# A change to a kernel

A Trainium2 kernel in raw Bass. Each change is traced through the code before it is run; then its result is given, and at the end why.

## The inputs

From the reference program:

~~~python
D_MODEL = 1024
BATCH = 1
SEQ = 512
DEPTH = 1
NSA_HEADS = 8
NSA_KV_GROUPS = 2
NSA_HEAD_DIM = 64
CMP_BLOCK = 32
CMP_STRIDE = 16
CMP_HIDDEN = 128
SEL_BLOCK = 64
SEL_TOPK = 8
WINDOW = 512
Q_BLOCK = 128
GLA_HEADS = 4
GLA_DK = 64
GLA_DV = 128
GLA_CHUNK = 64
GLA_LOWRANK = 16
GLA_TAU = 16.0
D_FF = 2816
EPS = 1e-6
NEG_INF = -1e30
FORCE = 1e9
NSA_Q_W = NSA_HEADS * NSA_HEAD_DIM
NSA_KV_W = NSA_KV_GROUPS * NSA_HEAD_DIM
GLA_K_W = GLA_HEADS * GLA_DK
GLA_V_W = GLA_HEADS * GLA_DV
D_MIX = NSA_Q_W + GLA_V_W
IN_SPLITS = (NSA_Q_W, NSA_KV_W, NSA_KV_W, NSA_KV_W, NSA_KV_W, NSA_KV_W, NSA_KV_W, NSA_HEADS * 3, GLA_K_W, GLA_K_W, GLA_V_W, GLA_V_W, GLA_LOWRANK)
D_IN_PROJ = sum(IN_SPLITS)
D_POOL = D_MODEL
POOL_GROUPS = 4
POOL_GROUP_DIM = D_POOL // POOL_GROUPS
POOL_WINDOWS = (2, 4, 8, 16)
D_MLSTM = D_MODEL
MLSTM_HEADS = 4
HEAD_DIM = D_MLSTM // MLSTM_HEADS
N_DIRS = 2
CONV_WIDTH = 5
CHUNK = 128
N_BRANCHES = 2
NEG_INIT = -1e30
_drawn_inputs = setup_inputs
def setup_inputs(seed=0):
    out = dict(first_inputs(seed))
    for name, value in second_inputs(seed + 1).items():
        if name != "x":
            out[name + "_2"] = value
    return out
def setup_inputs(seed=0):
    import zlib
    import numpy as np
    out = dict(_drawn_inputs(seed))
    spreads = {}
    factors = {'ffn1_norm': 3.915,
     'nsa_pe_k': 64.0,
     'nsa_pe_v': 32.961,
     'gla_norm': 21.793,
     'ffn2_norm': 5.996,
     'conv_qk_b_2': 8.0,
     'b_igate_2': 51.494,
     'nsa_w1_k': 5.354,
     'nsa_w2_k': 5.082}
    for name, (base, spread) in spreads.items():
        noise = np.random.default_rng([zlib.crc32(name.encode()), seed]).standard_normal(out[name].shape)
        drawn = base * np.exp(spread * noise) if base else spread * noise
        out[name] = __import__('jax').numpy.asarray(drawn.astype(out[name].dtype))
    for name, factor in factors.items():
        out[name] = (out[name] * factor).astype(out[name].dtype)
    return out
~~~

## The kernel

This version passes the check below. Parts that the changes do not touch are left out, as marked.

~~~python
from contextlib import ExitStack
import concourse.bass as bass
import numpy as np
from concourse import mybir
F32 = mybir.dt.float32
F32R = mybir.dt.float32r
I32 = mybir.dt.int32
ALU = mybir.AluOpType
ACT = mybir.ActivationFunctionType
AX = mybir.AxisListType
P = 128
T = 512
D = 1024
DC = D // P
TT = T // P
# ... lines 16 to 19 left out
NH, NG, DH = 8, 2, 64
HPG = NH // NG
CMP_BLOCK, CMP_STRIDE, CMP_HID = 32, 16, 128
NCMP = (T - CMP_BLOCK) // CMP_STRIDE + 1
NC32 = NCMP + 1
GH, GDK, GDV, GC = 4, 64, 128, 64
# ... lines 26 to 28 left out
VW = MD + 1
# ... lines 30 to 32 left out
MT_KC, MT_VC, MT_GATE, MT_GK, MT_GQ, MT_Q, MT_VS, MT_VW, MT_KS, MT_KW, MT_GR, MT_GV = (
    0, 1, 2, 3, 5, 7, 11, 12, 13, 14, 15, 19)
MTILES = 23
def kept(t):
    return t if t < MT_Q else t - HPG
RING = 3
POOL_ADDS = 4
PV_BANK = 4
# ... lines 41 to 47 stand in the diff
U_PROJ = U_FFN1 + FFN_UNITS
U_MIXOUT = U_PROJ + MTILES
U_FFN2 = U_MIXOUT + DC
V_UNITS = DC // 2
U_VALUES = (U_FFN2 + FFN_UNITS, U_FFN2 + FFN_UNITS + V_UNITS + 1)
# ... lines 53 to 64 left out
for _name, _width in (("ident", P), ("ones", P), ("eps", 1), ("one", 1), ("dist", T), ("keep", T),
# ... lines 66 to 82 left out
        self.engine, self.sem, self.n, self.offset = engine, sem, 0, 0
# ... lines 84 to 88 left out
        self.offset, self.per, self.first = i * per, per, self.n
# ... lines 90 to 92 left out
def build(nc, dram, out):
    with ExitStack() as ctx:
        def sb(name, shape, dt=F32, scope=ctx):
            return scope.enter_context(nc.sbuf_tensor(name, shape, dt))
        def sem(name):
            return ctx.enter_context(nc.semaphore(name))
        ps = ctx.enter_context(nc.psum_tensor("ps", [P, 8, T], F32))
# ... lines 100 to 121 left out
        ident, ones = c_("ident"), c_("ones")
# ... lines 123 to 131 left out
        mixer = ExitStack()
        own = ExitStack()
        queries = sb("queries", [P, HPG, T], F32, own)
        own.close()
        o_hi = sb("o_hi", [P, HPG, T], F32R, mixer)
        own = ExitStack()
        cbias = sb("cbias", [P, TT * NH * NC32], F32, own)
        own.close()
        o_lo = sb("o_lo", [P, HPG, T], F32R, mixer)
        own = ExitStack()
        w1 = sb("w1", [P, 2, CMP_BLOCK // 2, CMP_HID], F32, own)
        own.close()
        pc_t = sb("pc_t", [P, NH, T], F32, mixer)
        third_t = pc_t[:, 4:4 + NG, :]
        gel_four, pc_t = pc_t[:, NG, 0:NG * HPG * NC32].rearrange("p (g n) -> p g n", g=NG), pc_t[:, 0:NG, :]
        own = ExitStack()
        gtmp = sb("gtmp", [P, 8, T], F32, own)
        own.close()
# ... lines 150 to 155 stand in the diff
        gel = sb("gel", [P, 2, NG * NC32], F32, mixer)
        kc_t = sb("kc_t", [P, NC32], F32, mixer)
# ... lines 158 to 165 stand in the diff
        state = sb("state", [P, 2, 2, GDV], F32, mixer)
        mixer.close()
        second = ExitStack()
        n_hi = sb("n_hi", [P, DC, T], F32R, second)
# ... lines 170 to 206 left out
        prob = scr[:, 0:2 * RING, :]
        def turned(m, g):
            return third_t[:, g, :] if m % 3 == 2 else prob_t[:, 2 * (m % 3) + g, :]
        def tile_(t):
            return proj[:, kept(t), :]
# ... lines 212 to 236 left out
        score_ready, neg_done, exp_done = sem("score_ready"), sem("neg_done"), sem("exp_done")
        prob_done, turn_ready, prob_t_done = sem("prob_done"), sem("turn_ready"), sem("prob_t_done")
        pv_done, oc_done = sem("pv_done"), sem("oc_done")
        o_hi_done, o_lo_done = sem("o_hi_done"), sem("o_lo_done")
# ... lines 241 to 243 left out
        kst_copied, gv_copied = sem("kst_copied"), sem("gv_copied")
        a_ready, a_done, a_used, i_used = sem("a_ready"), sem("a_done"), sem("a_used"), sem("i_used")
        add_ready, state_done = sem("add_ready"), sem("state_done")
        gsq_done, grms_done = sem("gsq_done"), sem("grms_done")
        grstd_done, o_copied, go_scaled = sem("grstd_done"), sem("o_copied"), sem("go_scaled")
        rl_done = sem("rl_done")
# ... lines 250 to 268 left out
        down_done = sem("down_done")
        silu_done = sem("silu_done")
        hid_done, hid_hi_done, hid_lo_done = sem("hid_done"), sem("hid_hi_done"), sem("hid_lo_done")
        x_done = sem("x_done")
# ... lines 273 to 281 stand in the diff
        row_args, row_exp = sem("row_args"), sem("row_exp")
        edge_done, edge_exp = sem("edge_done"), sem("edge_exp")
        tokrow_ready, tokrow_done = sem("tokrow_ready"), sem("tokrow_done")
        ev_done = sem("ev_done")
# ... lines 286 to 335 left out
        def unit(c, per=0, i=0):
# ... lines 337 to 366 left out
        def _(pool):
# ... lines 368 to 382 left out
            for tt in range(TT):
                own = o_tok[:, tt, :].rearrange("p (h d) -> p h d", h=GH)
# ... lines 385 to 392 left out
            for n in range(POOL_ADDS):
                pool.wait_ge(sum_done, n + 1)
                nc.gpsimd.tensor_tensor(sum_piece(n), sum_piece(n), x_piece(n), ALU.add).then_inc(x_out_pool, 1)
        @block.tensor
        def _(pe):
# ... lines 398 to 448 left out
            def spread_columns(bank, columns):
                for q in range(TT):
                    mm = nc.tensor.matmul(ps[:, bank, q * P:(q + 1) * P], columns[:, q:q + 1].to_broadcast([P, P]),
                                          ident, start=True, stop=True)
# ... lines 453 to 575 left out
            def compressed_heads():
                pe.wait_ge(gate_done, 1)
                pe.wait_ge(gel_done, 2 + NG)
# ... lines 579 to 592 left out
            def compressed_scores():
                pe.wait_ge(proj_done, 2 + MT_Q + HPG)
# ... lines 595 to 604 left out
            def turn_values():
                for b, t in enumerate((MT_VS, MT_VW)):
                    pe.wait_ge(proj_done, 2 + t + 1)
                    for tt in range(TT):
                        at = slice(tt * P, (tt + 1) * P)
                        mm = nc.tensor.transpose(ps[:, 4 + b, at], tile_(t)[:, at], ident)
                    mm.then_inc(tok_ready, 1)
            def turn_compressed():
                pe.wait_ge(cprob_done, 1)
                pe.wait_ge(tok_done, 2)
                for g in range(NG):
                    for qt in range(TT):
                        four = c_score[:, qt, g * HPG:(g + 1) * HPG, :].rearrange("p h n -> p (h n)")
                        mm = nc.tensor.transpose(ps[:, 4 + g, qt * P:(qt + 1) * P], four, ident)
                    mm.then_inc(cmp_pe, 1)
            def turn_linear_values(h):
                pe.wait_ge(proj_done, 2 + MT_GV + h + 1)
                for tt in range(TT):
# ... lines 623 to 662 stand in the diff
                                                  pc_t[r, g, :], start=False, stop=True, skip_group_check=True)
# ... lines 664 to 670 stand in the diff
                        mm = nc.tensor.matmul(ps[:, HALF_BANK + half, m * P:(m + 1) * P], k_in[r, m, tok], q_in[r, m, tok],
# ... lines 672 to 679 stand in the diff
                        at = n % 2 * 2 * GDV + m * GDV
                        mm = nc.tensor.matmul(ps[r, ADD_BANK, at:at + GDV],
                                              kst_tok[ck, tt, m * P + half * GDK:m * P + (half + 1) * GDK],
                                              gv_tok[ck, tt, h * GDV:(h + 1) * GDV], start=True, stop=True,
                                              skip_group_check=True)
                    mm.then_inc(add_ready, 1)
                def linear_intra(tt):
                    pe.wait_ge(a_done, tt + 1)
                    for h, m, half in HEADS_OF:
                        at = O_AT + m * P
                        mm = nc.tensor.matmul(ps[:, HALF_BANK + half, at:at + P], intra[:, half, m, :],
                                              gv_tok[:, tt, h * GDV:(h + 1) * GDV], start=(m == 0), stop=False, skip_group_check=True)
                    mm.then_inc(i_used, 1)
                def linear_inter(n):
                    if n:
                        pe.wait_ge(state_done, n)
                        for h, m, half in HEADS_OF:
                            r = slice(half * GDK, (half + 1) * GDK)
                            ck, at = slice(n % 2 * GC, (n % 2 + 1) * GC), O_AT + m * P
                            mm = nc.tensor.matmul(ps[ck, HALF_BANK + half, at:at + P], q_in[r, m, n * GC:(n + 1) * GC],
                                                  state[r, m, n % 2, :], start=False, stop=False,
                                                  skip_group_check=True)
                        mm.then_inc(a_used, 1)
                def linear_turn(tt):
                    pe.wait_ge(go_scaled, tt + 1)
                    if tt == TT - 1:
                        pe.wait_ge(go_done, 1)
                    for h, m, half in HEADS_OF:
# ... lines 708 to 749 stand in the diff
                def __getitem__(self, at):
                    return (self.first if at[1] < HPG else self.second)[at]
            def to_stream(u0, n, hi, lo, ready):
                def two(i, chunks=None):
                    for j in range(2):
                        pe.wait_ge(x_done, DC * n + 2 * i + j - 1)
                        tile_unit(unit(u0 + j, 2, i), 2 + j, hi, lo, chunks if j == 0 else None, first=HPG)
# ... lines 757 to 798 left out
            def mlstm(h, units=True, core=True):
# ... lines 800 to 834 left out
                def step(n):
# ... lines 836 to 967 left out
        def _(act):
            def head(un):
                u, turn, slot = un
                act.wait_ge(raw_full[slot], 16 * (turn + 1))
                act.wait_ge(unit_done, u - 1)
                nc.scalar.activation(w_hi[:, slot, :], w_raw[:, slot, :], ACT.Copy).then_inc(w_hi_done, 1)
# ... lines 974 to 984 left out
            def raw_head(n, c, gain):
# ... lines 986 to 989 left out
                nc.scalar.activation(h_hi[:, c, :], x[:, c, :], ACT.Copy, scale=weight(gain, c)).then_inc(raw_hi_done, 1)
            def root(n):
                act.wait_ge(ssq_done, n + 1)
                nc.scalar.activation(r_col[:, :], ps[:, 0, 0:TT], ACT.Sqrt, scale=1.0 / D, bias=c_("eps")).then_inc(rms_done, 1)
            def root_row(n):
                act.wait_ge(spread_done, n + 1)
                nc.scalar.activation(r_row[:, :], ps[:, 6 if n == 3 else 1, :], ACT.Copy).then_inc(r_row_done, 1)
            def root_of_both():
                act.wait_ge(ssq_done, 4)
                nc.scalar.activation(x_col[:, :], ps[:, 5, 0:TT], ACT.Sqrt, scale=1.0 / D, bias=c_("eps")).then_inc(rms_done, 1)
                act.wait_ge(mean_done, 1)
                nc.scalar.activation(r_col[:, :], g_col[:, 0:TT], ACT.Sqrt, scale=1.0 / D, bias=c_("eps")).then_inc(rms_done, 1)
            def stream_head(c):
                act.wait_ge(hn_done, c + 1)
                nc.scalar.activation(n_hi[:, c, :], ps[:, STREAM_BANKS[c % 2], :], ACT.Copy).then_inc(hn_hi_done, 1)
            def ffn(u0, n, norm_of, gain):
                def pair(i, first=False):
                    for f in range(2):
# ... lines 1008 to 1019 left out
                        nc.scalar.activation(hid_hi[:, bass.ds(2 * i + f, 1), :].rearrange("p a t -> p (a t)"),
                                             hid[:, f, :], ACT.Copy).then_inc(hid_hi_done, 1)
# ... lines 1022 to 1044 left out
            def project():
# ... lines 1046 to 1056 left out
                def linear_gate(u):
                    act.wait_ge(proj_done, 2 + u + 1)
                    nc.scalar.activation(tile_(u), tile_(u), ACT.Silu).then_inc(gr_done, 1)
                for u in range(MTILES):
# ... lines 1061 to 1073 left out
                    elif u == 9:
# ... lines 1075 to 1079 left out
                        for g in range(NG):
                            own = gel[:, 1, g * NCMP:g * NCMP + NC32].unsqueeze(1).to_broadcast([P, HPG, NC32])
                            nc.scalar.activation(gel_four[:, g, :].rearrange("p (j n) -> p j n", j=HPG), own, ACT.Copy
                                                 ).then_inc(gel_done, 1)
                    elif u == 14:
                        act.wait_ge(cexp_ready, 1)
                        flat = c_score.rearrange("p q h n -> p (q h n)")
                        nc.scalar.activation(flat, flat, ACT.Exp).then_inc(cexp_done, 1)
                    elif u == 18:
                        act.wait_ge(cmp_pe, 6)
                        nc.scalar.activation(pc_t[:, 1, :], ps[:, 5, :], ACT.Copy).then_inc(pct_done[1], 1)
# ... lines 1091 to 1097 left out
            def linear_values(h):
                act.wait_ge(gv_turned, h + 1)
                nc.scalar.activation(gv_tok[:, :, h * GDV:(h + 1) * GDV],
                                     ps[:, GV_BANKS[h], :].rearrange("p (q d) -> p q d", q=TT), ACT.Copy
                                     ).then_inc(gv_copied, 1)
            def duplicate():
                act.wait_ge(proj_done, 2 + 2)
                for s in range(2):
                    for g in range(NG):
                        for half in range(2):
                            act.dma_start(dup[half * DH:(half + 1) * DH, 2 * s + g, :],
                                          tile_(MT_KC + s)[g * DH:(g + 1) * DH]).then_inc(dup_in, 16)
            def decay_arguments():
                for m in range(2):
                    act.wait_ge(z_ready, m + 1)
                    nc.scalar.activation(gtmp[:, 4 * m, :], ps[:, 6 + m, :], ACT.Identity, bias=p_("b_a", m, m + 1))
                    link(nc.scalar.activation(gtmp[:, 4 * m + 1, :], ps[:, 6 + m, :], ACT.Abs, bias=p_("b_a", m, m + 1)))
            def logarithms():
                for m in range(2):
                    link(nc.scalar.activation(gtmp[:, 4 * m + 2, :], gtmp[:, 4 * m + 1, :], ACT.Exp, scale=-1.0))
                for m in range(2):
                    nc.scalar.activation(gtmp[:, 4 * m + 1, :], gtmp[:, 4 * m + 2, :], ACT.Ln, bias=c_("one")
                                         ).then_inc(gln_done, 1)
            def decays(m):
                b = gtmp[:, 4 * m + 3, :]
                act.wait_ge(b_done, m + 1)
                nc.scalar.activation(decay[:, m, :], b, ACT.Exp, scale=1.0 / 16).then_inc(eb_done, 1)
                nc.scalar.activation(gtmp[:, 4 * m + 1, :], b, ACT.Exp, scale=-1.0 / 16).then_inc(eb_done, 1)
# ... lines 1126 to 1147 stand in the diff
                def linear_squares(tt):
                    act.wait_ge(a_used, 2 * tt + 1)
                    for h, m, half in HEADS_OF:
                        k, at = 2 * half + m, O_AT + m * P
                        nc.scalar.activation(square_junk[:, k * P:(k + 1) * P], ps[:, HALF_BANK + half, at:at + P], ACT.Square,
                                             accum_out=g_col[:, tt * GH + k:tt * GH + k + 1]).then_inc(gsq_done, 1)
                def linear_root():
                    act.wait_ge(gsq_done, GH * TT)
                    nc.scalar.activation(g_col[:, :], g_col[:, :], ACT.Sqrt, scale=1.0 / GDV, bias=c_("eps")
                                         ).then_inc(grms_done, 1)
# ... lines 1158 to 1178 stand in the diff
                head_of(HPG - 1)
            def to_stream(u0, n, gain):
                for c in range(DC - 1):
                    head(unit(u0 + c + 2))
                    if c < HPG:
# ... lines 1184 to 1186 left out
                for c in range(HPG, DC):
# ... lines 1188 to 1190 left out
            def take_values(half):
                act.wait_ge(unit_done, U_VALUES[half] + V_UNITS)
                for tt in range(TT):
                    nc.scalar.activation(values_out_of(tt, half), ps[:, tt, :].rearrange("p (h d) -> p h d", h=2), ACT.Copy,
                                         scale=r_col[:, tt:tt + 1]).then_inc(values_out, 1)
# ... lines 1196 to 1218 left out
            def scale_x(c):
                nc.scalar.activation(x[:, c, :], x[:, c, :], ACT.Copy, scale=p_("g_final", c, c + 1)).then_inc(xg_done, 1)
            def gate_logarithms():
# ... lines 1222 to 1226 left out
                nc.scalar.activation(rows_of[1], rows_of[2], ACT.Ln, bias=c_("one")).then_inc(row_l, 1)
            def row_exponentials():
                act.wait_ge(edge_done, 1)
                nc.scalar.activation(edge[:, 4, :], edge[:, 4, :], ACT.Exp).then_inc(edge_exp, 1)
# ... lines 1231 to 1235 left out
                nc.scalar.activation(row_i[0:64, :], raw_i, ACT.Copy).then_inc(row_exp, 1)
            def mlstm(h, units=True, core=True):
# ... lines 1238 to 1251 left out
                def centre(j):
# ... lines 1253 to 1256 left out
                    nc.scalar.activation(scr[:, 2 + j % 2, :], ps[:, head_bank(j, core), :], ACT.Copy,
                                         scale=p_("conv_w")[:, bass.ds(at, 1)])
# ... lines 1259 to 1271 left out
                def decays(d):
                    act.wait_ge(dlog_done, 2 * p + d + 1)
                    nc.scalar.activation(d_mat[:, d, :], d_mat[:, d, :], ACT.Exp).then_inc(dexp_done, 1)
# ... lines 1275 to 1284 left out
                def y_head():
                    for e in range(2):
                        act.wait_ge(y_done, Y_FREE + 2 * p + e + 1)
                        nc.scalar.activation(y_hi[:, bass.ds(2 * p + e, 1), :].rearrange("p a t -> p (a t)"),
                                             yb[:, e, :], ACT.Copy).then_inc(y_hi_done, 1)
                before = {1: [lambda: decays(0), lambda: decays(1)], 6: [squared, root], HEAD_UNITS: [y_head]}
                for j in range(HEAD_UNITS + 1):
# ... lines 1292 to 1300 left out
                    for i in () if units else GATE_B_AT_ACT[j]:
# ... lines 1302 to 1305 left out
                        nc.scalar.activation(merged[:, i, :], ps[:, i % 2, :], ACT.Sigmoid,
                                             bias=p_("b_merge", DC + i, DC + i + 1)).then_inc(ev_done, 1)
# ... lines 1308 to 1311 left out
            def merge_a():
                with act.Fori(0, DC // 2) as i:
                    for j in range(2):
# ... lines 1315 to 1317 left out
                        nc.scalar.activation(gate[:, j, :], ps[:, 4 + 2 * j, :], ACT.Sigmoid,
                                             bias=p_("b_merge")[:, bass.ds(2 * i + j, 1)]).then_inc(mg_sig, 1)
# ... lines 1320 to 1322 left out
                        nc.scalar.activation(m_hi[:, at, :], merged[:, at, :], ACT.Copy).then_inc(m_hi_done, 1)
            def pooled():
                act.wait_ge(mg_done, DC + 2)
                act.dma_start(inv_count[:, :, :].rearrange("p w t -> p (w t)"), dram["inv_count"]).then_inc(inv_in, 16)
                def pool_head(c):
                    act.wait_ge(pool_done, c + 1)
                    nc.scalar.activation(y_hi[:, c, :], scr[:, c, :], ACT.Copy).then_inc(y_hi_done, 1)
                for j in range(DC):
# ... lines 1331 to 1336 left out
                    nc.scalar.activation(u_pad[:, j % 2, 8:8 + T], ps[:, 2 + j % 2, :], ACT.Copy).then_inc(ev_done, 1)
# ... lines 1338 to 1351 left out
                for n in range(2):
                    head(unit(U_MIX2 + n + 2))
                    for c in range(4 * n, 4 * n + 4):
                        act.wait_ge(y_done, Y_FREE + 2 * MH + c + 1)
                        nc.scalar.activation(y_hi[:, c, :], scr[:, c, :], ACT.Copy).then_inc(y_hi_done, 1)
            def output():
# ... lines 1358 to 1360 left out
                for tt in range(TT - 1):
                    act.wait_ge(out_done, tt + 1)
                    nc.scalar.activation(merged[:, 2 * (tt % 2):2 * (tt % 2) + 2, :], ps[:, 2 * tt:2 * tt + 2, :], ACT.Square,
                                         accum_out=g_col[:, tt:tt + 1]).then_inc(osq_done, 1)
# ... lines 1365 to 1367 left out
                for half in range(2):
                    act.wait_ge(out_done, TT + half)
                    nc.scalar.activation(merged[:, 2 + half, :], ps[:, 2 * TT - 2 + half, :], ACT.Square,
                                         accum_out=g_col[:, TT - 1 + half:TT + half]).then_inc(osq_done, 1)
                    act.wait_ge(osq_done, TT + half)
                    if half == 0:
                        nc.scalar.activation(g_col[:, TT - 1:TT], g_col[:, TT - 1:TT], ACT.Identity, scale=1.0 / D,
                                             bias=c_("eps")).then_inc(half_done, 1)
# ... lines 1376 to 1383 left out
            def first_head(u):
                act.wait_ge(raw_full[u], 16)
                nc.scalar.activation(w_hi[:, u, :], w_raw[:, u, :], ACT.Copy).then_inc(w_hi_done, 1)
# ... lines 1387 to 1413 left out
        def _(dve):
# ... lines 1415 to 1431 left out
            def inverse(n):
                dve.wait_ge(rms_done, n + 1)
                nc.vector.reciprocal(r_col[:, :], r_col[:, :]).then_inc(rstd_done, 1)
# ... lines 1435 to 1443 left out
            def ffn(u0, n, norm_of, gain):
# ... lines 1445 to 1464 left out
                for half in range(2):
                    for d in range(4 * half, 4 * half + 4):
# ... lines 1467 to 1470 left out
                        nc.vector.scalar_tensor_tensor(x[:, d, :], ps[:, d, :], 0.5, x[:, d, :],
                                                       ALU.mult, ALU.add).then_inc(x_done, 1)
# ... lines 1473 to 1488 left out
            def beside_projections():
# ... lines 1490 to 1508 left out
                for m in range(2):
# ... lines 1510 to 1512 left out
                    nc.vector.tensor_tensor_scan(s[3], c_("keep"), s[2], 0.0, ALU.mult, ALU.add).then_inc(b_done, 1)
# ... lines 1514 to 1562 left out
                chain.link(nc.vector.tensor_reduce(c_sum[:, :], sc3, AX.X, ALU.add))
                chain.link(nc.vector.reciprocal(c_max[:, :], c_sum[:, :]))
                g0 = gate_tok[:, :, :].rearrange("p q (h b) -> p (q h) b", b=3)[:, :, 0]
# ... lines 1566 to 1570 left out
                dve.wait_ge(cmp_pe, 5)
                nc.vector.tensor_copy(pc_t[:, 0, :], ps[:, 4, :]).then_inc(pct_done[0], 1)
                take(19, 21)
                biases(0)
                negative(0)
# ... lines 1576 to 1610 stand in the diff
                                            ALU.subtract).then_inc(o_lo_done, 1)
                def linear_mask(tt):
                    dve.wait_ge(a_ready, tt + 1)
                    if tt:
                        dve.wait_ge(i_used, tt)
                    nc.vector.copy_predicated(intra[:, :, :, :],
# ... lines 1617 to 1623 stand in the diff
                        dve.wait_ge(a_used, n - 1)
                    for m in range(2):
                        at = n % 2 * 2 * GDV + m * GDV
                        new, add = state[:, m, (n + 1) % 2, :], ps[:, ADD_BANK, at:at + GDV]
                        if n == 0:
                            ins = nc.vector.tensor_copy(new, add)
                        else:
                            end = n * GC + GC - 1
                            ins = nc.vector.scalar_tensor_tensor(new, state[:, m, n % 2, :], decay[:, m, end:end + 1], add,
                                                                 ALU.mult, ALU.add)
                    ins.then_inc(state_done, 1)
                def linear_copy(tt):
                    dve.wait_ge(gsq_done, GH * (tt + 1))
                    nc.vector.tensor_copy(o_tok[:, tt, :].rearrange("p (e d) -> p e d", e=2),
                                          ps[:, HALF_BANK:HALF_BANK + 2, O_AT:T]).then_inc(o_copied, 1)
                def linear_out(tt):
                    dve.wait_ge(go_turned, tt + 1)
                    dve.wait_ge(gr_done, GH)
# ... lines 1642 to 1677 stand in the diff
                    dve.wait_ge(unit_done, u0 + c + 1)
                    nc.vector.tensor_tensor(x[:, c, :], ps[:, 2 + c % 2, :], x[:, c, :], ALU.add).then_inc(x_done, 1)
                    if c < HPG:
                        raw_tail(n, c, gain)
                    if 1 <= c < DC - 1:
                        add_square(n, c)
                for c in range(HPG, DC):
# ... lines 1685 to 1762 left out
            def mlstm(h, units=True, core=True):
# ... lines 1764 to 1815 left out
                def step(n):
                    s, d = STEPS[n]
                    c = chunk_of(s, d)
                    if s < NCH - 1:
# ... lines 1820 to 1823 left out
                        for e in range(2):
                            new, add = c_state[:, d, e, :], ps[:, add_bank(n) + e, 0:VW]
# ... lines 1826 to 1842 left out
                def roots():
                    dve.wait_ge(hrms_done, p + 1)
                    nc.vector.reciprocal(r_col[:, :], r_col[:, :]).then_inc(hrstd_done, 1)
# ... lines 1846 to 1893 left out
            def merge_a():
                with dve.Fori(0, DC // 2) as i:
                    chain.enter(i, 2)
                    for j in range(2):
# ... lines 1898 to 1902 left out
                        nc.vector.tensor_tensor(m, m, gate[:, j, :], ALU.add).then_inc(mg_done, 1)
# ... lines 1904 to 1907 left out
            def pooled():
# ... lines 1909 to 1911 left out
                def tail(c, first):
                    dve.wait_ge(y_hi_done, first + c + 1)
                    nc.vector.tensor_tensor(y_lo[:, c, :], scr[:, c, :], y_hi[:, c, :].bitcast(F32), ALU.subtract
                                            ).then_inc(y_lo_done, 1)
                for c in range(DC):
# ... lines 1917 to 1920 left out
                    src, span, turn = u, 1, 0
                    while span < w:
# ... lines 1923 to 1925 left out
                        src, span, turn = dst, 2 * span, 1 - turn
# ... lines 1927 to 1959 left out
            dve.sem_inc(o_lo_done, 1)
# ... lines 1961 to 1991 left out
        at, width = CONSTS[name]
# ... lines 1993 to 2066 left out
        at, width = PARAMS[name]
# ... lines 2068 to 2105 left out
~~~

## The check

Each version is built for the chip and then run in the instruction-level simulator with its race detector on. The run must end, and the outputs must be finite and agree with the reference within bounds. A version can fail by a data race, a semaphore race, a deadlock, NaN or inf, wrong values, a read of memory that it has not written, or a refusal by the build. The simulator fills memory that was never written with NaN and refuses most reads of bytes that still belong to an earlier tile.

## Change 1, to the kernel above

~~~diff
--- before.py
+++ after.py
@@ -41,7 +41,8 @@
 HALF_BANK, ADD_BANK = 5, 7
 O_AT = 2 * P
 GO_BANKS = (6, 7, 5, 6)
-LIN_SLOTS = 6
+LIN_SLOTS = 3
+GO_SLOT = 15
 GV_BANKS = (5, 7, 6, 4)
 FFN_UNITS = 2 * FT + FT
 U_FFN1 = 0
@@ -150,6 +151,7 @@
         prob_t = sb("prob_t", [P, 4, T], F32, mixer)
         bias = sb("bias", [P, NG, T], F32, mixer)
         beyond = sb("beyond", [P, 2, T], F32, mixer)
+        nmax, psum_l = beyond[:, 0, 0:4 * RING], beyond[:, 1, 0:4 * RING]
         proj = sb("proj", [P, MTILES - HPG, T], F32, mixer)
         v_tok = sb("v_tok", [P, TT, 2, NG * DH], F32, mixer)
         gate_tok = sb("gate_tok", [P, TT, 3 * NH], F32, mixer)
@@ -158,8 +160,6 @@
         vc_tok = sb("vc_tok", [P, NG, DH], F32, mixer)
         c_max = sb("c_max", [P, TT * NH], F32, mixer)
         c_sum = sb("c_sum", [P, TT * NH], F32, mixer)
-        nmax = sb("nmax", [P, 2 * RING], F32, mixer)
-        psum_l = sb("psum_l", [P, 2 * RING], F32, mixer)
         decay = sb("decay", [P, 2, T], F32, mixer)
         gv_tok = sb("gv_tok", [P, TT, GH * GDV], F32, mixer)
         intra = sb("intra", [P, 2, 2, P], F32, mixer)
@@ -273,9 +273,21 @@
         dve_chain = sem("dve_chain")
         act_chain = sem("act_chain")
         out_sem = sem("out_sem")
-        PAIRS = [(j, b, qt) for j in range(HPG) for b in range(2) for qt in range(TT)]
-        NPAIR = len(PAIRS)
-        PER_J = NPAIR // HPG
+        BATCH_PARTS = [((0, 3),), ((0, 0), (0, 2)), ((0, 1), (1, 1)), ((1, 0), (1, 2)), ((1, 3),)]
+        PER_J = len(BATCH_PARTS)
+        NBATCH = HPG * PER_J
+        def parts_of(n):
+            at, found = 0, []
+            for i, (b, qt) in enumerate(BATCH_PARTS[n % PER_J]):
+                w = (qt + 1) * P
+                found.append((i, b, qt, at, w))
+                at += w
+            assert at == T
+            return n // PER_J, found
+        def parts_before(n):
+            return sum(len(BATCH_PARTS[k % PER_J]) for k in range(n))
+        def column(n, i, g):
+            return 4 * (n % RING) + 2 * i + g
         HEADS_OF = [(h, h // 2, h % 2) for h in range(GH)]
         x_out, x_out_pool = sem("x_out"), sem("x_out_pool")
         rows_in, row_l = sem("rows_in"), sem("row_l")
@@ -623,40 +635,41 @@
                     at = slice(tt * P, (tt + 1) * P)
                     mm = nc.tensor.transpose(ps[:, GV_BANKS[h], at], tile_(MT_GV + h)[:, at], ident)
                 mm.then_inc(gv_turned, 1)
-            def scores(m):
-                j, b, qt = PAIRS[m]
-                w = (qt + 1) * P
-                for g in range(NG):
-                    r = slice(g * DH, (g + 1) * DH)
-                    if m >= 1:
-                        pe.wait_ge(neg_done, 2 * m - 1 + g)
-                    nc.tensor.matmul(ps[:, g, 0:w], queries[r, j, qt * P:(qt + 1) * P],
-                                     tile_((MT_KS, MT_KW)[b])[r, 0:w], start=True, stop=True
-                                     ).then_inc(score_ready, 1)
+            def scores(n):
+                j, parts = parts_of(n)
+                for i, b, qt, at, w in parts:
+                    for g in range(NG):
+                        r = slice(g * DH, (g + 1) * DH)
+                        if n >= 1 and i == 0:
+                            pe.wait_ge(neg_done, 2 * parts_before(n) - 1 + g)
+                        nc.tensor.matmul(ps[:, g, at:at + w], queries[r, j, qt * P:(qt + 1) * P],
+                                         tile_((MT_KS, MT_KW)[b])[r, 0:w], start=True, stop=True
+                                         ).then_inc(score_ready, 1)
             def attention():
-                def turn(m):
-                    j, b, qt = PAIRS[m]
+                def turn(n):
                     for g in range(NG):
-                        pe.wait_ge(prob_done, 2 * m + g + 1)
-                        if m >= 1:
-                            pe.wait_ge(prob_t_done, 2 * m - 1 + g)
+                        pe.wait_ge(prob_done, 2 * parts_before(n + 1) - 1 + g)
+                        if n >= 1:
+                            pe.wait_ge(prob_t_done, 2 * n - 1 + g)
+                        for kt in range(TT):
+                            at = slice(kt * P, (kt + 1) * P)
+                            mm = nc.tensor.transpose(ps[:, 2 + g, at], prob[:, 2 * (n % RING) + g, at], ident)
+                        mm.then_inc(turn_ready, 1)
+                def values(n):
+                    j, parts = parts_of(n)
+                    if n % PER_J == 0:
+                        pe.wait_ge(o_lo_done, j + 1)
+                    pe.wait_ge(prob_t_done, 2 * n + 2)
+                    for i, b, qt, first, w in parts:
                         for kt in range(qt + 1):
-                            at = slice(kt * P, (kt + 1) * P)
-                            mm = nc.tensor.transpose(ps[:, 2 + g, at], prob[:, 2 * (m % RING) + g, at], ident)
-                        mm.then_inc(turn_ready, 1)
-                def values(m):
-                    j, b, qt = PAIRS[m]
-                    if m % PER_J == 0:
-                        pe.wait_ge(o_lo_done, j + 1)
-                    pe.wait_ge(prob_t_done, 2 * m + 2)
-                    for kt in range(qt + 1):
-                        for g in range(NG):
-                            mm = nc.tensor.matmul(ps[g * DH:(g + 1) * DH, PV_BANK, qt * P:(qt + 1) * P],
-                                                  v_tok[:, kt, b, g * DH:(g + 1) * DH],
-                                                  turned(m, g)[:, kt * P:(kt + 1) * P],
-                                                  start=(m % PER_J == 0), stop=False, skip_group_check=True)
+                            at = slice(first + kt * P, first + (kt + 1) * P)
+                            for g in range(NG):
+                                mm = nc.tensor.matmul(ps[g * DH:(g + 1) * DH, PV_BANK, qt * P:(qt + 1) * P],
+                                                      v_tok[:, kt, b, g * DH:(g + 1) * DH], turned(n, g)[:, at],
+                                                      start=(n % PER_J == 0 and kt == 0), stop=False,
+                                                      skip_group_check=True)
                     mm.then_inc(pv_done, 1)
-                    if m % PER_J == PER_J - 1:
+                    if n % PER_J == PER_J - 1:
                         r = slice(j * NC32, (j + 1) * NC32)
                         for g in range(NG):
                             mm = nc.tensor.matmul(ps[g * DH:(g + 1) * DH, PV_BANK, :], vc_tok[r, g, :],
@@ -664,7 +677,9 @@
                         mm.then_inc(oc_done, 1)
                 def linear_scores(tt):
                     tok = slice(tt * P, (tt + 1) * P)
-                    if tt:
+                    if tt == 0:
+                        pe.wait_ge(gv_copied, GH)
+                    else:
                         pe.wait_ge(o_copied, tt)
                     for h, m, half in HEADS_OF:
                         r = slice(half * GDK, (half + 1) * GDK)
@@ -672,8 +687,8 @@
                                               start=True, stop=True)
                     mm.then_inc(a_ready, 1)
                 def state_addition(n):
-                    if n:
-                        pe.wait_ge(state_done, n)
+                    if n >= 2:
+                        pe.wait_ge(state_done, n - 1)
                     tt, ck = n // 2, slice(n % 2 * GC, (n % 2 + 1) * GC)
                     for h, m, half in HEADS_OF:
                         r = slice(half * GDK, (half + 1) * GDK)
@@ -708,42 +723,39 @@
                         at = (2 * half + m) * GDV
                         mm = nc.tensor.transpose(ps[:, GO_BANKS[tt], h * P:(h + 1) * P], o_tok[:, tt, at:at + GDV], ident)
                     mm.then_inc(go_turned, 1)
-                def linear(m):
-                    tt, step = m // LIN_SLOTS, m % LIN_SLOTS
-                    if tt < TT:
-                        if step == 0 and tt:
-                            state_addition(2 * tt)
-                        elif step == 1:
-                            if tt == 0:
-                                pe.wait_ge(gv_copied, GH)
-                                state_addition(0)
-                            linear_scores(tt)
-                        elif step == 2:
-                            linear_intra(tt)
-                            linear_inter(2 * tt)
-                        elif step == 3:
-                            linear_inter(2 * tt + 1)
-                            if tt < TT - 1:
-                                state_addition(2 * tt + 1)
-                    elif 26 <= m < 26 + TT:
-                        linear_turn(m - 26)
-                for m in range(NPAIR):
-                    if m + 2 < NPAIR:
-                        scores(m + 2)
-                    if m == 0:
+                def linear_states(tt):
+                    linear_inter(2 * tt)
+                    linear_inter(2 * tt + 1)
+                    for n in (2 * tt + 1, 2 * tt + 2):
+                        if n < T // GC - 1:
+                            state_addition(n)
+                for n in range(NBATCH):
+                    tt, step = (n - 1) // LIN_SLOTS, (n - 1) % LIN_SLOTS
+                    beside = 1 <= n and tt < TT
+                    late = n % PER_J == 2 and n > 2
+                    if n + 2 < NBATCH:
+                        scores(n + 2)
+                    if n == 0:
                         pe.wait_ge(pct_done[0], 1)
                         turn_linear_values(2)
                         turn_linear_values(3)
-                    linear(m)
-                    late = m % PER_J == 2 and m > 2
+                    if beside and step == 0:
+                        linear_scores(tt)
+                    if n >= 2 and not late:
+                        values(n - 2)
+                    if n == 1:
+                        state_addition(0)
+                    elif beside and step == 2:
+                        linear_states(tt)
+                    if beside and step == 1:
+                        linear_intra(tt)
+                    if GO_SLOT <= n < GO_SLOT + TT:
+                        linear_turn(n - GO_SLOT)
+                    turn(n)
                     if late:
-                        turn(m)
-                    if m >= 2:
-                        values(m - 2)
-                    if not late:
-                        turn(m)
-                values(NPAIR - 2)
-                values(NPAIR - 1)
+                        values(n - 2)
+                values(NBATCH - 2)
+                values(NBATCH - 1)
             class Joined:
                 def __init__(self, first, second):
                     self.first, self.second = first, second
@@ -1126,22 +1138,20 @@
                 act.wait_ge(kst_diff, m + 1)
                 nc.scalar.activation(gtmp[:, 4 * m + 2, :], gtmp[:, 4 * m + 2, :], ACT.Exp,
                                      scale=1.0 / 16).then_inc(kst_exp, 1)
-            def exponent(m):
-                w = (PAIRS[m][2] + 1) * P
-                for g in range(NG):
-                    r = 2 * (m % RING) + g
-                    act.wait_ge(neg_done, 2 * m + g + 1)
-                    nc.scalar.activation(prob[:, r, 0:w], prob[:, r, 0:w], ACT.Exp, scale=-1.0,
-                                         bias=nmax[:, r:r + 1], accum_out=psum_l[:, r:r + 1]).then_inc(exp_done, 1)
+            def exponent(n):
+                for i, b, qt, at, w in parts_of(n)[1]:
+                    for g in range(NG):
+                        own, col = prob[:, 2 * (n % RING) + g, at:at + w], column(n, i, g)
+                        act.wait_ge(neg_done, 2 * (parts_before(n) + i) + g + 1)
+                        nc.scalar.activation(own, own, ACT.Exp, scale=-1.0, bias=nmax[:, col:col + 1],
+                                             accum_out=psum_l[:, col:col + 1]).then_inc(exp_done, 1)
             def attention():
-                def copy(m):
-                    w = (PAIRS[m][2] + 1) * P
-                    if m >= 3:
-                        act.wait_ge(pv_done, m - 2)
+                def copy(n):
+                    if n >= 3:
+                        act.wait_ge(pv_done, n - 2)
                     for g in range(NG):
-                        act.wait_ge(turn_ready, 2 * m + g + 1)
-                        nc.scalar.activation(turned(m, g)[:, 0:w], ps[:, 2 + g, 0:w], ACT.Copy
-                                             ).then_inc(prob_t_done, 1)
+                        act.wait_ge(turn_ready, 2 * n + g + 1)
+                        nc.scalar.activation(turned(n, g), ps[:, 2 + g, :], ACT.Copy).then_inc(prob_t_done, 1)
                 def head_of(j):
                     act.wait_ge(oc_done, j + 1)
                     nc.scalar.activation(o_hi[:, j, :], ps[:, PV_BANK, :], ACT.Copy).then_inc(o_hi_done, 1)
@@ -1158,21 +1168,22 @@
                 def linear_head(h):
                     act.wait_ge(go_done, TT)
                     nc.scalar.activation(h_hi[:, 4 + h, :], gated_v[:, h, :], ACT.Copy).then_inc(go_hi, 1)
-                for m in range(NPAIR):
-                    if m == 0:
+                for n in range(NBATCH):
+                    if n == 0:
                         linear_values(2)
                         linear_values(3)
-                    if m + 2 < NPAIR:
-                        exponent(m + 2)
-                    copy(m)
-                    if m % PER_J == 1 and m > 1:
-                        head_of(m // PER_J - 1)
-                    if m % LIN_SLOTS == 4 and m < TT * LIN_SLOTS:
-                        linear_squares(m // LIN_SLOTS)
-                    if m == 23:
+                    if n + 2 < NBATCH:
+                        exponent(n + 2)
+                    if n and n % LIN_SLOTS == 0 and n <= TT * LIN_SLOTS:
+                        linear_squares(n // LIN_SLOTS - 1)
+                    copy(n)
+                    if n % PER_J == 1 and n > 1:
+                        head_of(n // PER_J - 1)
+                    if n == TT * LIN_SLOTS + 1:
                         linear_root()
-                    if m >= 30:
-                        linear_head(m - 30)
+                    if n == NBATCH - 1:
+                        linear_head(0)
+                        linear_head(1)
                 load_root()
                 for h in range(2, GH):
                     linear_head(h)
@@ -1576,35 +1587,37 @@
                 take(21, 22)
             def biases(j):
                 if j:
-                    dve.wait_ge(neg_done, 2 * PER_J * j)
+                    dve.wait_ge(neg_done, 2 * parts_before(PER_J * j))
                 for g in range(NG):
                     h = j + HPG * g
                     ins = nc.vector.tensor_scalar(bias[:, g, :], c_("dist"), c_("slope")[:, h:h + 1], None, ALU.mult)
                 ins.then_inc(bias_done, 1)
                 dve.wait_ge(bias_done, j + 1)
-            def negative(m):
-                j, b, qt = PAIRS[m]
-                w = (qt + 1) * P
-                for g in range(NG):
-                    r = 2 * (m % RING) + g
-                    dve.wait_ge(score_ready, 2 * m + g + 1)
-                    if m >= RING:
-                        dve.wait_ge(turn_ready, 2 * (m - RING) + g + 1)
-                    nc.vector.tensor_tensor_reduce(prob[:, r, 0:w], ps[:, g, 0:w], bias[:, g, T - w:T],
-                                                   -1.0, 3.0e38, ALU.add, ALU.min, nmax[:, r:r + 1]
-                                                   ).then_inc(neg_done, 1)
+            def negative(n):
+                for i, b, qt, at, w in parts_of(n)[1]:
+                    for g in range(NG):
+                        col = column(n, i, g)
+                        if i == 0:
+                            dve.wait_ge(score_ready, 2 * parts_before(n + 1) - 1 + g)
+                        if n >= RING and i == 0:
+                            dve.wait_ge(turn_ready, 2 * (n - RING) + g + 1)
+                        nc.vector.tensor_tensor_reduce(prob[:, 2 * (n % RING) + g, at:at + w], ps[:, g, at:at + w],
+                                                       bias[:, g, T - w:T], -1.0, 3.0e38, ALU.add, ALU.min,
+                                                       nmax[:, col:col + 1]).then_inc(neg_done, 1)
             def attention():
-                def finish(m):
-                    j, b, qt = PAIRS[m]
-                    w, r = (qt + 1) * P, 2 * (m % RING)
-                    dve.wait_ge(exp_done, 2 * m + 2)
-                    nc.vector.reciprocal(psum_l[:, r:r + 2], psum_l[:, r:r + 2]).then_inc(rl_done, 1)
-                    dve.wait_ge(rl_done, m + 1)
-                    for g in range(NG):
-                        h = j + HPG * g
-                        nc.vector.tensor_scalar(prob[:, r + g, 0:w], prob[:, r + g, 0:w], psum_l[:, r + g:r + g + 1],
-                                                gate_tok[:, qt, 3 * h + b + 1:3 * h + b + 2], ALU.mult, ALU.mult
-                                                ).then_inc(prob_done, 1)
+                def finish(n):
+                    j, parts = parts_of(n)
+                    sums = psum_l[:, column(n, 0, 0):column(n, 0, 0) + 2 * len(parts)]
+                    dve.wait_ge(exp_done, 2 * parts_before(n + 1))
+                    nc.vector.reciprocal(sums, sums).then_inc(rl_done, 1)
+                    dve.wait_ge(rl_done, n + 1)
+                    for i, b, qt, at, w in parts:
+                        for g in range(NG):
+                            h, col = j + HPG * g, column(n, i, g)
+                            own = prob[:, 2 * (n % RING) + g, at:at + w]
+                            nc.vector.tensor_scalar(own, own, psum_l[:, col:col + 1],
+                                                    gate_tok[:, qt, 3 * h + b + 1:3 * h + b + 2], ALU.mult, ALU.mult
+                                                    ).then_inc(prob_done, 1)
                 def tail_of(j):
                     dve.wait_ge(o_hi_done, j + 1)
                     nc.vector.tensor_tensor(o_lo[:, j, :], ps[:, PV_BANK, :], o_hi[:, j, :].bitcast(F32),
@@ -1617,7 +1630,7 @@
                                               c_("gmask").bitcast(I32).unsqueeze(1).unsqueeze(1).to_broadcast([P, 2, 2, P]),
                                               ps[:, HALF_BANK:HALF_BANK + 2, 0:O_AT].rearrange("p e (m t) -> p e m t", m=2)).then_inc(a_done, 1)
                 def linear_state(n):
-                    dve.wait_ge(add_ready, n + 1)
+                    dve.wait_ge(add_ready, n + 2 if n % 2 and n < T // GC - 2 else n + 1)
                     if n >= 1:
                         dve.wait_ge(state_done, n)
                     if n >= 2:
@@ -1642,36 +1655,34 @@
                     own = gated_v[:, :, tt * P:(tt + 1) * P]
                     nc.vector.scalar_tensor_tensor(own, ps[:, GO_BANKS[tt], :].rearrange("p (h t) -> p h t", h=GH), p_("g_gla"), own,
                                                    ALU.mult, ALU.mult).then_inc(go_done, 1)
-                def linear(m):
-                    tt, step = m // LIN_SLOTS, m % LIN_SLOTS
-                    if tt < TT:
-                        if step == 0 and tt:
+                def linear(n):
+                    tt, step = (n - 1) // LIN_SLOTS, (n - 1) % LIN_SLOTS
+                    if 1 <= n <= TT * LIN_SLOTS:
+                        if step == 0:
+                            linear_mask(tt)
+                        elif step == 1:
+                            if tt:
+                                linear_state(2 * tt - 1)
                             linear_state(2 * tt)
-                        elif step == 1:
-                            if tt == 0:
-                                linear_state(0)
-                            linear_mask(tt)
-                        elif step == 3 and tt < TT - 1:
-                            linear_state(2 * tt + 1)
-                        elif step == 5:
+                        else:
                             linear_copy(tt)
-                    elif m == 24:
+                    elif n == TT * LIN_SLOTS + 2:
                         dve.wait_ge(grms_done, 1)
                         nc.vector.reciprocal(g_col[:, :], g_col[:, :]).then_inc(grstd_done, 1)
-                    elif 26 <= m < 26 + TT:
-                        linear_out(m - 26)
+                    elif GO_SLOT <= n < GO_SLOT + TT:
+                        linear_out(n - GO_SLOT)
                 negative(1)
-                for m in range(NPAIR):
-                    finish(m)
-                    if m == 0:
+                for n in range(NBATCH):
+                    finish(n)
+                    if n == 0:
                         take(22, 23)
-                    if m % PER_J == 2 and m > 2:
-                        tail_of(m // PER_J - 1)
-                    if m + 2 < NPAIR:
-                        if (m + 2) % PER_J == 0:
-                            biases((m + 2) // PER_J)
-                        negative(m + 2)
-                    linear(m)
+                    if n % PER_J == 2 and n > 2:
+                        tail_of(n // PER_J - 1)
+                    if n + 2 < NBATCH:
+                        if (n + 2) % PER_J == 0:
+                            biases((n + 2) // PER_J)
+                        negative(n + 2)
+                    linear(n)
                 tail_of(HPG - 1)
             def to_stream(u0, n, gain):
                 for c in range(DC):
~~~

### Trace

1. Hunks in order.
 - Constants: `LIN_SLOTS` 6→3, new `GO_SLOT = 15`.
 - SBUF: `nmax`, `psum_l` become 12-column views of `beyond` rows 0 and 1; their own tensors go.
 - `PAIRS` gives way to `BATCH_PARTS`, `parts_of`, `parts_before`, `column`.
 - PE: `scores`, `turn`, `values` per batch (banks 0-1, 2-3, 4); `linear_scores` and `state_addition` waits (banks 5-7); new schedule.
 - ACT: `exponent`, `copy`, new slots for squares, root and heads.
 - DVE: `biases`, `negative`, `finish`, `linear_state` wait, new slots.

2. Batch shapes. Widths per batch are 512; 128+384; 256+256; 128+384; 512, so `assert at == T` holds. `PER_J` = 5, `NBATCH` = 20, and parts per j are 1+2+2+2+1 = 8. All eight (b, qt) pairs appear once. `parts_before` gives 0, 1, 3, 5, 7, 8.

3. Who owns the bytes of `beyond`? `gtmp` is 8 rows of T, closed just before `prob_t` (4), `bias` (2) and `beyond` (2), so `beyond` rows 0 and 1 lie on `gtmp` rows 6 and 7. Row 6 holds the `kst_exp` value for m=1, row 7 holds `b` for m=1. `negative(0)` writes row 6 after `dve.wait_ge(cmp_pe, 5)`. Could row 6 still be wanted? No printed attention line turns kst, and `state_addition(0)` reads `kst_tok` without a wait of its own. The kst turn therefore belongs to the projection phase, but its exact place and the location of `square_junk` are in omitted lines. Printed readers of row 7 are ACT's `decays(1)`, and the accumulating exponent waits `neg_done`, which DVE raises only after `dve.wait_ge(cmp_pe, 5)`. No printed conflict appears; this remains the residual risk.

4. Is each column written before it is read? `column` spans 4(n%3)+2i+g, at most 11. `negative` writes `nmax[col]`, `exponent` reads it after `neg_done >= 2*(parts_before(n)+i)+g+1`, and writes `psum_l[col]`. For n=1: waits 3, 4, 5, 6. `finish(1)` waits `exp_done` 6 and reciprocates columns 4..7, exactly two parts. `finish(0)` takes columns 0..1 only. Reuse by batch 3 goes through `turn_ready` 1+g, which follows `prob_done`, so earlier readers are finished. Both operands stay in SBUF at [P,1], legal for either engine.

5. Scores banks. `score_ready` rises part by part, g inside. `negative(1)` waits 5 for g=0 (the last g=0 matmul) and 6 for g=1, so PE has left each bank before DVE enters. `scores(2)` waits `neg_done` 5 and 6, when DVE has read both parts of bank 0, then bank 1. Last, n=19: `parts_before(20)` is 32, so waits 63 and 64 of 64. Part 1's `start=True` clears written bits only; part 0's data stays, as the Trainium skill's PSUM page states, and nothing adds to it.

6. Does `scores(2)` read `tile_(MT_KW)` too soon, being ahead of `turn_linear_values`? It waits for `negative(1)`, which DVE issues after `take(21, 22)`. Tile 14 is long taken if takes run in tile order; the omitted `take` body decides the detail, while the printed calls go upward. Batches 0 and 1 use b=0 only, as the first two pairs did.

7. Turn and copy. `turn(n)` waits `prob_done` 2·parts_before(n+1)−1+g: 1, 2 for n=0; 5, 6 for n=1. All four 128-column blocks are filled. `prob_t_done` 2n−1+g frees bank 2+g. `copy(n)` waits `pv_done` n−2, which is `values(n-3)`, matching the three-slot `turned`. `negative` of part 1 needs no second `turn_ready` wait, since part 0 of the same row waited.

8. Does the new start flag drop a partial sum? Batch 0 is (0,3): at kt=0 each g starts and clears its two quadrants of bank 4; kt 1..3 add in columns 384:512. Batch 1 writes columns 0:128 and 256:384, whose bits are clear, so the first matmul overwrites and later ones add. Batch 2 covers 128:256. All four blocks have bits set before the `pc_t` matmul. The two g values occupy different quadrants. The suspicion closes.

9. Bank 4 turnover. `values(5)` at n=7 is late: after `turn(7)` it waits `o_lo_done` 2. That comes from `tail_of(0)` at DVE n=7, after `finish(7)`, behind `head_of(0)` at ACT n=6, behind `oc_done` 1 from `values(4)` at PE n=6. No cycle. For j=0 `o_lo_done` is seeded by `sem_inc`. The turn of linear values in bank 4 is copied before `copy(0)` on ACT, and `values(0)` waits for that copy.

10. Linear trips on PE: n=1 scores(0), addition 0; n=2 intra(0); n=3 inter(1), additions 1 and 2; n=4 scores(1). DVE: mask(0), state(0), copy(0) at n=1, 2, 3; then n=5 state(1), state(2). Could addition 2 meet a DVE read in bank 7? `linear_inter(1)` already waited `state_done` 1, and `linear_state(1)` waits `add_ready` n+2 = 3, after both additions. Middle: PE n=6 waits `state_done` 2 and 3, then adds 3 and 4; state(3) waits 5. Last: additions 5, 6 at n=9, state(5) waits 7, state(6) waits 7; n=12 adds none.

11. State ring: state(2) overwrites slot 1 read by inter(1), and waits `a_used` 1. State(3) overwrites slot 0 read by inter(2), and waits 2. State(1) writes slot 0, which nothing has read yet.

12. Banks 5-6: squares(0) on ACT n=3 waits `a_used` 1, issued by PE n=3 before `turn(3)`; ACT's `copy(3)` comes after squares, so no loop. DVE copy(0) waits `gsq_done` 4, and `linear_scores(1)` waits `o_copied` 1. `linear_scores(0)` waits `gv_copied` 4, which also precedes addition 0. Mask and intra are chained by `a_ready`, `a_done`, `i_used`.

13. Tail: root at ACT n=13, reciprocal at DVE n=14, turns at PE n=15..18, `linear_out` at DVE n=15..18. The turn at n=18 reuses bank 6 and waits `go_done` 1 from n=15. ACT n=19 heads wait `go_done` 4 from DVE n=18. The Pool scaling loop is omitted; its producers keep the same totals of 4 copies and 1 reciprocal.

14. `biases(1)` at DVE n=3 waits `neg_done` 16, all of j=0's negatives, before rewriting `bias`; `negative(5)` follows. Exponents read `prob` and `nmax`, not the `bias` tensor, so the rewrite is safe.

15. Weighing: every printed count matches its producers and no cycle was found. The riskiest new access is `nmax` over `gtmp` row 6, closed as far as printed by `dve.wait_ge(cmp_pe, 5)` and by the kst turn lying in the projection phase. The forecast is a pass, with doubt left for omitted aliases.

Verdict before the run: it passes the check (chance of passing: 77 in 100).

### Result

The version failed with a data race.

~~~text
PsumBankConflict: PSUM bank conflict (core 0): PE WRITE(ps) and the earlier PE WRITE(ps) both use PSUM bank 7, partitions 0-31, and nothing orders them: the earlier instruction is PE instruction #2343 and engine PE is only synchronized with PE instructions through #2306. PSUM collision: two Tensor Engine matmuls from different row tiles (stationary operands at SBUF partitions 64 and 0, tiling mode 64x64) write the same PSUM bank quadrant (partitions 0-63 and 0-63) without ordering. The PE array runs different row tiles of one tiling mode concurrently; on trn2 this is NRT error 1004 (PSUM_COLLISION) at 4 or more fp32 columns per matmul and silently wrong sums at 1-2 columns.
Prior Instruction I-1635 :  PE Matmult out=[dt.float32@ps_set+3968:[[4096, 64], [1, 128]]] in=[dt.float32@gv_tok_set+131328:[[2048, 64], [1, 128]], dt.float32@proj_set+622720:[[9728, 64], [1, 64]]] start_tensor_calc=True stop_tensor_calc=True tile_size=(64, 64) tile_position=(64, 0) 
Current Instruction I-1638 :  PE Matmult wait:S[state_done]>=1 out=[dt.float32@ps_set+3584:[[4096, 64], [1, 128]]] in=[dt.float32@gv_tok_set+512:[[2048, 64], [1, 128]], dt.float32@proj_set+256:[[9728, 64], [1, 64]]] start_tensor_calc=True stop_tensor_calc=True tile_size=(64, 64) tile_position=(0, 0) 
~~~

## Trying a fix

Two `state_addition` calls overlap in bank 7. The prior write, at 3968 = 7*512 + 384 from stationary partition 64, is addition 1 with m=1; the current one, at 3584 from partition 0 and waiting `state_done` 1, is addition 2. Both write partitions 0-63. `linear_states(0)` issues them back to back, and the relaxed `pe.wait_ge(state_done, n - 1)` only proves that `linear_state(0)` ended. The old wait for n ordered them through DVE. It cannot return: `linear_state(1)` now waits `add_ready` 3, which addition 2 itself supplies. PE must instead wait for addition n-1, that is `add_ready` n. The same line cures pairs 3/4 and 5/6. Additions 0/1 are ordered by `linear_inter(1)`; the other printed 64-row matmuls, in `scores`, `linear_scores` and `linear_inter`, keep one row tile per bank.

~~~diff
--- before.py
+++ after.py
@@ -690,4 +690,5 @@
                     if n >= 2:
                         pe.wait_ge(state_done, n - 1)
+                        pe.wait_ge(add_ready, n)
                     tt, ck = n // 2, slice(n % 2 * GC, (n % 2 + 1) * GC)
                     for h, m, half in HEADS_OF:
~~~

`add_ready` n comes from the last matmul of addition n-1, already issued on PE, so the wait ends and puts all four earlier writes before the next row tile. It needs nothing from DVE, so it closes no cycle, and the count stays 7 in all. DVE still reads bank 7 only after both additions of a pair. What remains is a fault hidden behind this one, above all left-out uses of `beyond` or `gtmp` bytes. A pass is likely. Chance of passing: 84 in 100.

The patched version passed the check.

The pass confirms that completion of the earlier addition was the missing order for 1/2, and for 3/4 and 5/6, the other pairs that the change had exposed; the patched version was not run on a chip. The patch cures the fault and gives up the overlap inside each pair. For n = 3 and 5 its wait adds no order. The same wait could stand between the two additions in `linear_states`.

## Why change 1 failed

Two TensorE writes from different row tiles of one tiling mode may not overlap in one bank and quadrant, and disjoint columns do not help. The rule is stated by the message and the Trainium skill's PSUM page.

Before the change, `if n: pe.wait_ge(state_done, n)` made DVE consume each addition before the next.

At 128 fp32 columns, the page's measurements give error 1004 for such overlapping writes, so a chip would be harmed too.

The trace in hindsight. Step 10 went wrong. It asked "Could addition 2 meet a DVE read in bank 7?" and closed on the DVE side only. It never asked whether addition 2 could meet addition 1, both PE writes. Issue order on one queue was silently taken as sufficient.

The printed code was enough: `ck` gives rows 64 then 0, the output is always in `ADD_BANK`, and the loop `for n in (2 * tt + 1, 2 * tt + 2)` places the two additions back to back. The new guard asks for `state_done` 1, 3, 5 for n = 2, 4, 6, and `linear_inter(2 * tt + 1)` has already waited for those same counts. It therefore orders nothing between the two additions of a pair.

Step 1 listed the changed wait without recording that the old one had also separated PE writes. Step 15 matched counts with their producers, which did not address this pair, and the riskiest place it named, `nmax` over `gtmp`, is not the failure.

To carry over. When a wait between two matmul groups is loosened or they are brought together, compare the tiling modes and the start partitions of their stationary operands. If the two are different row tiles of one tiling mode and the outputs share a bank and quadrant, a wait covering the first group's completion or an explicit drain is needed even on one engine and with disjoint columns.
